# A change to a kernel

A Trainium2 kernel in Tile. Each change is traced through the code before it is run; then its result is given, and at the end why.

## The inputs

From the reference program:

~~~python
D_MODEL = 1024
BATCH = 1
SEQ = 1024
DEPTH = 1
DEC_BATCH = 8
DEC_SEQ = 1
PAST_LEN = 8192
PAGE_SIZE = 128
MIX_WIDTH = D_MODEL
POOL_WIDTH = MIX_WIDTH // 2
POOL_WINDOWS = (2, 4, 8, 16)
POOL_GROUPS = len(POOL_WINDOWS)
POOL_GROUP_WIDTH = POOL_WIDTH // POOL_GROUPS
POOL_BUF = max(POOL_WINDOWS) - 1
GLA_WIDTH = MIX_WIDTH - POOL_WIDTH
GLA_HEADS = 4
GLA_DV = GLA_WIDTH // GLA_HEADS
GLA_DK = GLA_DV // 2
GLA_KEY_WIDTH = GLA_HEADS * GLA_DK
GLA_GATE_RANK = 16
GLA_GATE_NORM = 16.0
GLA_CHUNK = 64
MEM_TOKENS = 256
MEM_HEADS = 4
MEM_HEAD_DIM = D_MODEL // MEM_HEADS
D_FF = 4 * D_MODEL
EPS = 1e-6
SPLITS = (POOL_WIDTH, POOL_WIDTH + GLA_KEY_WIDTH, POOL_WIDTH + 2 * GLA_KEY_WIDTH,
          POOL_WIDTH + 2 * GLA_KEY_WIDTH + GLA_WIDTH, POOL_WIDTH + 2 * GLA_KEY_WIDTH + 2 * GLA_WIDTH)
IN_COLS = POOL_WIDTH + 2 * GLA_KEY_WIDTH + 2 * GLA_WIDTH + GLA_GATE_RANK
kernel_name = 'hybrid_pool_gla_memxattn_step'
~~~

The reference program's inputs, by name, type and shape:

~~~text
x_prompt: float32 [1, 1024, 1024]
x_sample: float32 [8, 1, 1024]
state_pool: float32 [1, 8, 15, 512]
state_gla: float32 [1, 8, 4, 64, 128]
cache_mem_k: float32 [1, 8, 256, 4, 256]
cache_mem_v: float32 [1, 8, 256, 4, 256]
mem_prompt: float32 [1, 256, 1024]
norm_mix_g: float32 [1, 1024]
w_in: float32 [1, 1024, 2064]
w_forget_up: float32 [1, 16, 256]
b_forget: float32 [1, 256]
w_pool: float32 [1, 4, 128, 128]
pool_scale: float32 [1, 512]
gla_norm_g: float32 [1, 4, 128]
w_out: float32 [1, 1024, 1024]
mem_norm_g: float32 [1, 1024]
w_km: float32 [1, 1024, 1024]
w_vm: float32 [1, 1024, 1024]
norm_mem_g: float32 [1, 1024]
w_qm: float32 [1, 1024, 1024]
w_om: float32 [1, 1024, 1024]
norm_ffn_g: float32 [1, 1024]
w_up: float32 [1, 1024, 4096]
w_down: float32 [1, 4096, 1024]
norm_final_g: float32 [1024]
~~~

## The kernel

This version passes the check below. Parts that the changes do not touch are left out, as marked.

~~~python
from contextlib import ExitStack
import concourse.bass as bass
import concourse.tile as tile
from concourse import mybir
from concourse.masks import make_identity
from concourse._compat import with_exitstack
F32 = mybir.dt.float32
F32R = mybir.dt.float32r
AF = mybir.ActivationFunctionType
ALU = mybir.AluOpType
AX = mybir.AxisListType
PSUM = bass.MemoryType.PSUM
DRAM = bass.MemoryType.DRAM
P = 128
D = 1024
KC = D // P
TP = 1024
NB = 8
NT = TP + NB
NG = 3
GS = NT // NG
POOL_W = (2, 4, 8, 16)
NBUF = 15
GH = 4
DK = 64
DV = 128
NCH = TP // P
MT = 256
MC = MT // P
MH = 4
MD = 256
FF = 4096
FC = 4
FB = FF // (FC * P)
HA = 512
HB = NT - HA
# ... lines 37 to 46 stand in the diff
ATTN = ("g0 ..... V00 N ... k0 g1 ........ q0 g2 .. q1 .. S00 .... T00 g3 . S01 ..... C00 T01 s00 V04 . s02 . s06 "
        "s04 g4 .. k1 q2 C01 .. w0 z0 S10 .... q3 g5 p00 k2 S11 p01 q4 . s12 T10 .. s16 .. C10 s14 . T11 . x0 V10 "
        "s10 . g6 C11 q5 . s20 . w1 s24 .. z1 S20 p10 k3 V14 s26 .... T20 g7 .. S21 .... s22 . T21 . C20 q7 V20 q6 "
        "s32 S30 w2 V24 p11 C21 O0 .. s34 x1 z2 s30 T30 S31 p20 V30 C30 p21 s36 w3 T31 . x2 V34 z3 p30 ... C31 p31 "
        "x3 ..")
@with_exitstack
def body(ctx, tc, a, o):
    nc = tc.nc
    V, A, G, PE, SY = nc.vector, nc.scalar, nc.gpsimd, nc.tensor, nc.sync
    const = ctx.enter_context(tc.tile_pool(name="const", bufs=1))
    S = ctx.enter_context(tc.tile_pool(name="S", bufs=19))
    dr = ctx.enter_context(tc.tile_pool(name="dr", bufs=1, space=DRAM))
    tmp = ctx.enter_context(tc.tile_pool(name="tmp", bufs=4))
    front = ctx.enter_context(ExitStack())
    sm = front.enter_context(tc.tile_pool(name="sm", bufs=2))
    wp = front.enter_context(tc.tile_pool(name="wp", bufs=2))
    front_p = ctx.enter_context(ExitStack())
    mp = front_p.enter_context(tc.tile_pool(name="mp", bufs=2, space=PSUM))
    accp = front_p.enter_context(tc.tile_pool(name="accp", bufs=2, space=PSUM))
    BANKS = NG
    def slot(shape, dt=F32, name="slot"):
        return S.tile(shape, dt, tag="s", name=name)
    def T(name, n=NT):
        return tmp.tile([P, n], F32, tag="t", name=name)
    def f(x):
        return x.bitcast(F32)
    def g3(x):
# ... lines 74 to 87 stand in the diff
            pt = mp.tile([P, 4, P], F32, tag="m", name="ptg")
            PE.transpose(pt[:, 0, :n], grow, ident[:n, :n])
            V.tensor_copy(out=gcol, in_=pt[:, 0, :n])
        return turn
    gains_turn = gains("mem_norm_g")
    mem = slot([P, MC, D], F32, "mem")
    for c in range(MC):
        SY.dma_start(mem[:, c, :], a["mem_prompt"][0, c * P:(c + 1) * P, :])
    ident = const.tile([P, P], F32, name="ident")
    make_identity(nc, ident)
    ones = const.tile([P, P], F32R, name="ones")
    V.memset(f(ones), 1.0)
    expb = const.tile([P, 1], F32, name="expb")
    V.memset(expb, -0.5 * LN_SHIFT * LN2)
    mask = const.tile([P, P], F32, name="mask")
    V.memset(mask, 1.0)
    G.affine_select(out=mask, in_=mask, compare_op=ALU.is_ge, fill=0.0, base=0, pattern=[[1, P]], channel_multiplier=-1)
    icnt = const.tile([P, 16], F32, name="icnt")
    G.iota(icnt, pattern=[[1, 16]], base=1, channel_multiplier=0, allow_small_or_imprecise_dtypes=True)
    V.reciprocal(out=icnt, in_=icnt)
    NR = NB * NBUF
    selw = const.tile([P, 4, NB], F32, name="selw")
    for gi, w in enumerate(POOL_W):
        V.memset(selw[:, gi, :], 1.0 / w)
        G.affine_select(out=selw[:, gi, :], in_=selw[:, gi, :], compare_op=ALU.is_ge, fill=0.0,
                        base=-(16 - w), pattern=[[-NBUF, NB]], channel_multiplier=1)
        G.affine_select(out=selw[:, gi, :], in_=selw[:, gi, :], compare_op=ALU.is_ge, fill=0.0,
                        base=NBUF - 1, pattern=[[NBUF, NB]], channel_multiplier=-1)
    sel2 = const.tile([2 * NB, NB], F32, name="sel2")
    sel2b = const.tile([2 * NB, NB], F32, name="sel2b")
    for t, r in ((sel2, 0), (sel2b, NB)):
        V.memset(t, 1.0)
        G.affine_select(out=t, in_=t, compare_op=ALU.is_equal, fill=0.0, base=-r, pattern=[[-1, NB]],
                        channel_multiplier=1)
    V.tensor_tensor(out=sel2, in0=sel2, in1=sel2b, op=ALU.add)
    gains_turn()
    def split(dst_hi, dst_lo, src, scale=None, eng=None):
        if scale is None:
            A.copy(out=dst_hi, in_=src)
            (eng or V).tensor_tensor(out=dst_lo, in0=src, in1=f(dst_hi), op=ALU.subtract)
        else:
            A.activation(out=dst_hi, in_=src, func=AF.Copy, scale=scale)
            V.scalar_tensor_tensor(out=dst_lo, in0=src, scalar=scale, in1=f(dst_hi), op0=ALU.mult, op1=ALU.subtract)
    def two(t):
        return t[:, 0, :], t[:, 1, :]
    def load_w(src, name):
        n = src.shape[1]
        K = src.shape[0] // P
        sv = src.rearrange("(k p) c -> p k c", p=P)
        out = []
        for k in range(0, K, 4):
            raw = wp.tile([P, 4, n], F32, tag="raw", name=name, bufs=3)
            SY.dma_start(raw, sv[:, k:k + 4, :])
            hi = wp.tile([P, 4, n], F32R, tag="whi", name=name + "h", bufs=3)
            lo = wp.tile([P, 4, n], F32R, tag="wlo", name=name + "l", bufs=3)
            split(hi, lo, raw)
            out += [(hi[:, i, :], lo[:, i, :]) for i in range(4)]
        return out
    ALL = [(g * GS, g * GS + GS) for g in range(NG)]
    HALVES = [[(0, HA)], [(HA, HA + HB // 2), (HA + HB // 2, NT)]]
    def gemm_steps(src, X, name, cols=ALL):
        W = src if isinstance(src, list) else load_w(src, name)
        acc = accp.tile([P, BANKS, 512], F32, tag="acc", name="acc")
        yield acc[:, :len(cols), :cols[0][1] - cols[0][0]]
        for k in range(len(W)):
            hi, lo = W[k]
            for i, (w, j) in enumerate(((hi, 0), (hi, 1), (lo, 0))):
                for g, (c0, c1) in enumerate(cols):
                    PE.matmul(acc[:, g, :c1 - c0], w, X[k][j][:, c0:c1],
                              start=(k == 0 and i == 0), stop=(k == len(W) - 1 and i == 2))
            yield
    def gemm_chunk(src, X, name):
        it = gemm_steps(src, X, name)
        acc = next(it)
        for _ in it:
            pass
        return acc
    going = []
    def begin(src, X, name, n, done, *args, cols=ALL):
        assert not going
        it = gemm_steps(src, X, name, cols)
        going.append((it, next(it), [n], done, args))
    def step():
        it, acc, n, done, args = going[0]
        next(it)
        n[0] -= 1
        if n[0] == 0:
            going.clear()
            done(acc, *args)
    def rsqrt_(out, v, t):
        A.activation(out=t, in_=v, func=AF.Ln, scale=2.0 ** -LN_SHIFT)
        A.activation(out=out, in_=t, func=AF.Exp, scale=-0.5, bias=expb[:out.shape[0]])
        A.activation(out=t, in_=out, func=AF.Square)
        V.tensor_tensor(out=t, in0=t, in1=v, op=ALU.mult)
        A.activation(out=t, in_=t, func=AF.Copy, scale=-0.5, bias=1.5)
        V.tensor_tensor(out=out, in0=out, in1=t, op=ALU.mult)
    tn = sm.tile([P, 3, NCH + 1], F32, tag="tn", name="tn", bufs=1)
    V.memset(tn, 1.0)
    def spread(out, col, n):
        for t0 in range(0, n, 512):
            pt = mp.tile([P, 512], F32, tag="m", name="ptr")
            for t in range(t0, min(t0 + 512, n), P):
                m = min(P, n - t)
                dg = sm.tile([P, P], F32, tag="k05", name="dg")
                V.tensor_scalar(out=dg[:m, :m], in0=ident[:m, :m], scalar1=col[:m, t // P:t // P + 1], scalar2=None,
                                op0=ALU.mult)
                PE.matmul(pt[:, t - t0:t - t0 + m], f(ones)[:m], dg[:m, :m], start=True, stop=True)
            m = min(512, n - t0)
            A.copy(out=out[:, t0:t0 + m], in_=pt[:, :m])
    def tokens_rsqrt():
        V.tensor_scalar(out=tn[:, 1, :], in0=tn[:, 0, :], scalar1=1.0 / D, scalar2=EPS, op0=ALU.mult, op1=ALU.add)
        rsqrt_(tn[:, 0, :], tn[:, 1, :], tn[:, 2, :])
    def tokens_sum(ss, name):
        pt = accp.tile([P, BANKS, 512], F32, tag="acc", name="pts")
        for g in range(NG):
            PE.matmul(pt[:, g, :GS], f(ones), ss[:, g * GS:(g + 1) * GS], start=True, stop=True)
        v, t = T("v"), T("vt")
        r = sm.tile([P, NT], F32, tag="rbc", name=name, bufs=1)
        V.tensor_scalar(out=g3(v), in0=pt[:, :, :GS], scalar1=1.0 / D, scalar2=EPS, op0=ALU.mult, op1=ALU.add)
        rsqrt_(r, v, t)
        rr.append(r)
    def tokens_spread(name):
        r = sm.tile([P, NT], F32, tag="rbc", name=name, bufs=1)
        spread(r, tn[:, 0, :], NT)
        rr.append(r)
    rr = []
    class SumSq:
        def __init__(self):
            self.ss = T("ss")
            self.n = 0
        def add(self, x):
            if self.n == 0:
                A.activation(out=self.ss, in_=x, func=AF.Square)
            else:
                sq = T("sq")
                A.activation(out=sq, in_=x, func=AF.Square)
                eng = V if self.n == KC - 1 else G
                eng.tensor_tensor(out=self.ss, in0=self.ss, in1=sq, op=ALU.add)
            self.n += 1
    w_in = a["w_in"][0]
    UC, QC, KCC, VC, GC = 0, 4, 6, 8, 12
    mkT_d = dr.tile([P, KC, MT], F32, name="mkT_d")
    mv_d = dr.tile([P, MC, D], F32, name="mv_d")
    xd = dr.tile([KC, P, NT], F32, name="xd")
    mn = [slot([P, KC, MT], F32R, "mn%d" % j) for j in range(2)]
    mr = sm.tile([P, 3, MC], F32, tag="mr", name="mr", bufs=1)
    rm = sm.tile([P, MT], F32, tag="k1", name="rm")
    WK, H, FW, xt = {}, [], [], []
    def k_load(c):
        w = WK[c] = slot([P, 2, KC, P], F32R, "wk")
        src = a["w_km"][0][:, c * P:(c + 1) * P].rearrange("(k p) c -> p k c", p=P)
        for i in range(2):
# ... lines 240 to 246 stand in the diff
            SY.dma_start(t, a["x_prompt"][0, i * 2 * P:(i + 1) * 2 * P, :].rearrange("(c p) d -> p c d", p=P))
        else:
            t = slot([NB, D], F32, "xs")
            SY.dma_start(t, a["x_sample"][:, 0, :])
        xt.append(t)
    def x_square(i):
        if i < 4:
            for j in range(2):
                A.activation(out=T("junk", D), in_=xt[i][:, j, :], func=AF.Square,
                             accum_out=tn[:, 0, 2 * i + j:2 * i + j + 1])
        else:
            A.activation(out=T("junk", D)[:NB], in_=xt[i], func=AF.Square, accum_out=tn[:NB, 0, NCH:])
    def mem_square():
        for c in range(MC):
            A.activation(out=T("junk", D), in_=mem[:, c, :], func=AF.Square, accum_out=mr[:, 0, c:c + 1])
        V.tensor_scalar(out=mr[:, 0, :], in0=mr[:, 0, :], scalar1=1.0 / D, scalar2=EPS, op0=ALU.mult, op1=ALU.add)
        rsqrt_(mr[:, 1, :], mr[:, 0, :], mr[:, 2, :])
    def mem_turn(c):
        for k in range(0, KC, 4):
            pt = mp.tile([P, 4, P], F32, tag="m", name="ptm")
            for kk in range(4):
                PE.transpose(pt[:, kk, :], mem[:, c, (k + kk) * P:(k + kk + 1) * P], ident)
            ms = slice(c * P, (c + 1) * P)
            mg = T("mg", 4 * P).rearrange("p (k n) -> p k n", k=4)
            V.tensor_tensor(out=mg, in0=pt, in1=gv["mem_norm_g"][:, k:k + 4].unsqueeze(2).broadcast_to([P, 4, P]),
# ... lines 272 to 278 stand in the diff
                PE.matmul(acc[:, 0, :MT], w[:, x, k, :], mn[y][:, k, :], start=(k == 0 and q == 0),
                          stop=(k == KC - 1 and q == 2))
        WK[c] = acc
    def k_scale(c):
        V.tensor_tensor(out=mkT[:, c, :], in0=WK.pop(c)[:, 0, :MT], in1=rm, op=ALU.mult)
    def k_turn(c):
        pt = mp.tile([P, 2, MT], F32, tag="m", name="ptk")
        for m in range(MC):
            PE.transpose(pt[:, 0, m * P:(m + 1) * P], mkT[:, c, m * P:(m + 1) * P], ident)
        A.copy(out=mk_tok[:, :, c * P:(c + 1) * P], in_=pt[:, 0, :].rearrange("p (m n) -> p m n", m=MC))
    def x_chunk(k):
        xT = T("xT")
        acc = accp.tile([P, BANKS, 512], F32, tag="acc", name="ptx")
        for t in range(NCH):
            PE.transpose(acc[:, t // 4, (t % 4) * P:(t % 4 + 1) * P], xt[t // 2][:, t % 2, k * P:(k + 1) * P], ident)
        PE.transpose(acc[:, 2, :NB], xt[4][:, k * P:(k + 1) * P], ident[:NB, :NB])
        V.tensor_copy(out=xT, in_=acc.rearrange("p g n -> p (g n)")[:, :NT])
        h = slot([P, 2, NT], F32R, "h%d" % k)
        split(h[:, 0, :], h[:, 1, :], xT, g_mix[:, k:k + 1])
        A.dma_start(xd[k], xT)
        H.append(two(h))
    def f_load():
        fraw = sm.tile([P, KC, 16], F32, tag="k05", name="fraw")
        with nc.allow_non_contiguous_dma(reason="16 columns"):
            SY.dma_start(fraw, w_in[:, 2048:2064].rearrange("(k p) c -> p k c", p=P))
        for k in range(0, KC, 4):
            t = sm.tile([P, 4, P], F32R, tag="k2", name="fw")
            V.memset(f(t), 0.0)
            split(t[:, :, 0:16], t[:, :, 16:32], fraw[:, k:k + 4, :])
            FW.extend(t[:, i, :] for i in range(4))
    def f_part(k):
        if k == 0:
            FW.append(accp.tile([P, BANKS, 512], F32, tag="acc", name="accf"))
        for j in range(2):
            for g in range(NG):
                PE.matmul(FW[KC][:, g, :GS], FW[k], H[k][j][:, g * GS:(g + 1) * GS],
                          start=(k == 0 and j == 0), stop=(k == KC - 1 and j == 1))
    def run(steps):
        for w in steps.split():
            if w[0] == ".":
                for _ in w:
                    step()
            else:
                STEPS[w[0]](*map(int, w[1:]))
    STEPS = {'l': k_load, 'x': x_load, 'q': x_square, 'S': mem_square, 'm': mem_turn, 'K': k_chunk, 'e': k_scale,
# ... lines 324 to 336 stand in the diff
    SY.dma_start(mkT_d, mkT)
    SY.dma_start(o["mk"][0, 0].rearrange("(c p) h d -> p c (h d)", p=P), mk_tok)
    misc = slot([P, 2 * NT], F32, "misc")
    vst = misc[:NB, 256:768]
    sp, pout = misc[:NR, 768:1280], misc[:NBUF + NB, 1280:1792]
    wfu = misc[:32, 1792:2048]
    flow = T("flow")
    V.tensor_tensor(out=g3(flow[:32]), in0=acc[:32, :, :GS], in1=g3(r1[:32]), op=ALU.mult)
    for i in range(2):
        SY.dma_start(wfu[16 * i:16 * i + 16], a["w_forget_up"][0])
    SY.dma_start(sp, a["state_pool"][0].rearrange("b j c -> (b j) c"))
    for b in range(NB):
        SY.dma_start(o["pool_s"][0, b, 0:NBUF - 1, :], sp[b * NBUF + 1:(b + 1) * NBUF, :])
    w_down = a["w_down"][0].rearrange("(j k p) c -> p j k c", j=2, p=P)
    UK = FF // (4 * P)
    wsd = {n: dr.tile([KC, P, UK, P], F32, name="wsd" + n) for n in "21"}
    def down_sums(u):
        m, k0 = u // 4, 4 * (u % 4)
        ws = slot([P, 3, 4, P], F32, "ws")
        for x, (i, j) in enumerate(((1, 0), (0, 0), (1, 1))):
            c0 = (i * KC // 2 + m) * P
            SY.dma_start(ws[:, x], w_down[:, j, k0:k0 + 4, c0:c0 + P])
        for x, n in enumerate("21"):
            V.tensor_tensor(out=ws[:, x], in0=ws[:, x], in1=ws[:, 2], op=ALU.add)
            SY.dma_start(wsd[n][u // 2][:, k0 % UK:k0 % UK + 4, :], ws[:, x])
    sums = list(range(2 * KC))
    def win(c, name):
        acc = gemm_chunk(w_in[:, c * P:(c + 1) * P], H, name)
        down_sums(sums.pop(0))
        return acc
    Z = slot([P, 2, NT], F32, "Z")
    Y = slot([P, 2, NT], F32, "Y")
    fs = sm.tile([P, 2, NB], F32, tag="fs", name="fs", bufs=1)
    ce = sm.tile([P, 2, NCH, 2], F32, tag="ce", name="ce", bufs=1)
    em = sm.tile([P, 2, NCH], F32, tag="em", name="em", bufs=1)
    elm = sm.tile([P, 2, NCH], F32, tag="elm", name="elm", bufs=1)
    el = sm.tile([P, 2, NCH], F32, tag="el", name="el", bufs=1)
    E1, E2 = Y, Z
    def forget():
        keep = T("keep", TP)
        V.memset(keep, 1.0)
        V.memset(keep.rearrange("p (n t) -> p n t", t=64)[:, :, 0:1], 0.0)
        for p in range(2):
            acc = accp.tile([P, BANKS, 512], F32, tag="acc", name="accz")
            for g in range(NG):
                PE.matmul(acc[:, g, :GS], wfu[:, p * P:(p + 1) * P], flow[:32, g * GS:(g + 1) * GS], start=True, stop=True)
            V.tensor_scalar(out=g3(Z[:, p, :]), in0=acc[:, :, :GS], scalar1=b_f[:, p:p + 1], scalar2=None, op0=ALU.add)
        V.scalar_tensor_tensor(out=Y, in0=Z, scalar=-1.0, in1=Z, op0=ALU.mult, op1=ALU.max)
        A.activation(out=Y, in_=Y, func=AF.Exp, scale=-1.0)
        A.activation(out=Y, in_=Y, func=AF.Ln, bias=1.0)
        V.scalar_tensor_tensor(out=Z, in0=Z, scalar=0.0, in1=Y, op0=ALU.min, op1=ALU.subtract)
        A.activation(out=fs, in_=Z[:, :, TP:], func=AF.Exp, scale=1.0 / 16)
        for q in range(2):
            V.tensor_tensor_scan(Y[:, q, :TP], keep, Z[:, q, :TP], 0.0, ALU.mult, ALU.add)
        zb = Y[:, :, :TP].rearrange("p q (n two t) -> p q n two t", t=64, two=2)
        V.tensor_copy(out=ce, in_=zb[:, :, :, :, 63])
        for q in range(2):
            V.tensor_tensor(out=zb[:, q, :, 0, :], in0=zb[:, q, :, 0, :],
                            in1=ce[:, q, :, 0:1].broadcast_to([P, NCH, 64]), op=ALU.subtract)
        A.activation(out=em, in_=ce[:, :, :, 0], func=AF.Exp, scale=1.0 / 16)
        A.activation(out=elm, in_=ce[:, :, :, 1], func=AF.Exp, scale=1.0 / 16)
        V.tensor_tensor(out=el, in0=em, in1=elm, op=ALU.mult)
        A.activation(out=E2[:, :, :TP], in_=Y[:, :, :TP], func=AF.Exp, scale=-1.0 / 16)
        A.activation(out=E1[:, :, :TP], in_=Y[:, :, :TP], func=AF.Exp, scale=1.0 / 16)
    PAD = 16
    PL = [slot([P, 2, NT], F32, "pl%d" % i) for i in range(2)]
    win_s = sm.tile([P, 4, NB], F32, tag="wins", name="win_s", bufs=1)
    ul = sm.tile([P, 4, NBUF + NB], F32, tag="ul", name="ul", bufs=1)
    def pool_in(gi):
        acc = win(UC + gi, "wu")
        U = T("U", PAD + NT)
        V.memset(U[:, :PAD], 0.0)
        V.tensor_tensor(out=g3(U[:, PAD:]), in0=acc, in1=g3(r1), op=ALU.mult)
        V.tensor_copy(out=ul[:, gi, :], in_=U[:, PAD + TP - NBUF:PAD + NT])
        return U
    def pool_win(gi, U):
        w = POOL_W[gi]
        s_, n, i = U, 1, 0
        ab = [T("W%d" % i, PAD + NT) for i in range(min(2, gi + 1))]
        while n < w:
            d_ = ab[i % 2]
            lo_ = 2 * n - 1
            G.tensor_tensor(out=d_[:, lo_:PAD + TP], in0=s_[:, lo_:PAD + TP], in1=s_[:, lo_ - n:PAD + TP - n], op=ALU.add)
            s_, n, i = d_, 2 * n, i + 1
        pl = PL[gi // 2][:, gi % 2, :]
        V.scalar_tensor_tensor(out=pl[:, w - 1:TP], in0=s_[:, PAD + w - 1:PAD + TP], scalar=1.0 / w,
                               in1=U[:, PAD + w - 1:PAD + TP], op0=ALU.mult, op1=ALU.subtract)
        V.tensor_tensor(out=pl[:, :w - 1], in0=s_[:, PAD:PAD + w - 1], in1=icnt[:, :w - 1], op=ALU.mult)
        V.tensor_tensor(out=pl[:, :w - 1], in0=pl[:, :w - 1], in1=U[:, PAD:PAD + w - 1], op=ALU.subtract)
        V.scalar_tensor_tensor(out=pl[:, TP:NT], in0=U[:, PAD + TP:PAD + NT], scalar=1.0 / w - 1.0, in1=win_s[:, gi, :],
                               op0=ALU.mult, op1=ALU.add)
    M = [None] * KC
    def pool_out(gi):
        ptp = mp.tile([P, 4, P], F32, tag="m", name="ptp")
        PE.transpose(ptp[:NBUF + NB, 0, :], ul[:, gi, :], ident)
        V.tensor_copy(out=pout[:, gi * P:(gi + 1) * P], in_=ptp[:NBUF + NB, 0, :])
        pr = slot([P, 2, NT], F32R, "pr")
        split(pr[:, 0, :], pr[:, 1, :], PL[gi // 2][:, gi % 2, :])
        w2 = wpool[gi]
        acc = accp.tile([P, BANKS, 512], F32, tag="acc", name="accp")
        for q, (x, y) in enumerate(((0, 0), (0, 1), (1, 0))):
            for g in range(NG):
                PE.matmul(acc[:, g, :GS], w2[x], pr[:, y, g * GS:(g + 1) * GS], start=(q == 0), stop=(q == 2))
        t = slot([P, 2, NT], F32R, "mp%d" % gi)
        split(g3(t[:, 0, :]), g3(t[:, 1, :]), acc[:, :, :GS], psc[:, gi:gi + 1])
        M[gi] = two(t)
    kinv, qd = [], []
    ks = sm.tile([P, 2, NB], F32, tag="ks", name="ks", bufs=1)
    qs = sm.tile([P, 2, NB, 2], F32, tag="qs", name="qs", bufs=1)
    V.memset(qs, 0.0)
    def keys(p):
        if p == 0:
            kinv.append(slot([P, 2, TP], F32, "kinv"))
        acc = win(KCC + p, "wk")
        t = T("kt")
        V.tensor_tensor(out=g3(t), in0=acc, in1=g3(r1), op=ALU.mult)
        G.tensor_tensor(out=kinv[0][:, p, :], in0=t[:, :TP], in1=E2[:, p, :TP], op=ALU.mult)
        V.tensor_copy(out=ks[:, p, :], in_=t[:, TP:])
    def queries(p):
        if p == 0:
            qd.append(slot([P, 2, TP], F32, "qd"))
        acc = win(QC + p, "wq")
        t = T("qt")
        V.scalar_tensor_tensor(out=g3(t), in0=acc, scalar=DK ** -0.5, in1=g3(r1), op0=ALU.mult, op1=ALU.mult)
        G.tensor_tensor(out=qd[0][:, p, :], in0=t[:, :TP], in1=E1[:, p, :TP], op=ALU.mult)
        for i in range(2):
            r = slice(64 * i, 64 * i + 64)
            V.tensor_copy(out=qs[r, p, :, i], in_=t[r, TP:])
    gt = []
    def gates(h):
        if h % 2 == 0:
            gt.append(slot([P, 2, NT], F32, "gt%d" % (h // 2)))
        acc = win(GC + h, "wg")
        t = T("g")
        e = T("ge")
        V.tensor_tensor(out=g3(t), in0=acc, in1=g3(r1), op=ALU.mult)
        A.activation(out=e, in_=t, func=AF.Exp, scale=-1.0)
        A.activation(out=e, in_=e, func=AF.Copy, bias=1.0)
        V.reciprocal(out=e, in_=e)
        V.scalar_tensor_tensor(out=gt[h // 2][:, h % 2, :], in0=t, scalar=g_gla[:, h:h + 1], in1=e,
                               op0=ALU.mult, op1=ALU.mult)
    vtok = []
    def values(h):
        if h == 0:
            vtok.extend(slot([P, 4, GH * DV], F32, "vtok%d" % i) for i in range(2))
        acc = win(VC + h, "wv")
        t = T("vt")
        V.tensor_tensor(out=g3(t), in0=acc, in1=g3(r1), op=ALU.mult)
        return t
    def values_turn(h, t):
        for i in range(2):
            pt = mp.tile([P, 4, P], F32, tag="m", name="ptv")
            for j in range(4):
                c = 4 * i + j
                PE.transpose(pt[:, j, :], t[:, c * P:(c + 1) * P], ident)
            A.copy(out=vtok[i][:, :, h * DV:(h + 1) * DV], in_=pt)
        pt = mp.tile([P, 4, P], F32, tag="m", name="ptvs")
        PE.transpose(pt[:NB, 0, :], t[:, TP:], ident)
        V.tensor_copy(out=vst[:, h * DV:(h + 1) * DV], in_=pt[:NB, 0, :])
    pts = mp.tile([P, 4, P], F32, tag="m", name="ptw")
    for gi in range(4):
        PE.matmul(pts[:, gi, :NB], sp[:, gi * P:(gi + 1) * P], selw[:NR, gi, :], start=True, stop=True)
    V.tensor_copy(out=win_s, in_=pts[:, :, :NB])
    U = pool_in(3)
    forget()
    pool_win(3, U)
    U = pool_in(2)
    pool_win(2, U)
    U = pool_in(1)
    pool_win(1, U)
    keys(0)
    keys(1)
    queries(0)
    queries(1)
    kinv, qd = kinv[0], qd[0]
    gates(0)
# ... lines 513 to 526 stand in the diff
    qzs = [zb_[:, 1, i, :].rearrange("p (q two n) -> p q two n", q=2, two=2) for i in range(2)]
    G.memset(zb_, 0.0)
    st_ = misc[:, 0:256].rearrange("p (q n) -> p q n", q=2)
    V.memset(st_, 0.0)
    stz = sm.tile([P, 2, 2, DV], F32, tag="zz", name="stz", bufs=1)
    V.memset(stz, 0.0)
    Mo = [[slot([P, 2, NT], F32R, "mo%d%d" % (i, j)) for j in range(2)] for i in range(2)]
    for h in range(GH):
        M[4 + h] = (Mo[h // 2][0][:, h % 2, :], Mo[h // 2][1][:, h % 2, :])
    GA, GK, GO = {}, {}, {}
    def half(h):
        return h // 2, slice(64 * (h % 2), 64 * (h % 2) + 64)
    def gla1(c):
        cs = slice(c * P, (c + 1) * P)
        acc = GA[c] = accp.tile([P, BANKS, 512], F32, tag="acc", name="accg")
        qz = qzs[c % 2]
        for i in range(2):
            r = slice(64 * i, 64 * i + 64)
            G.tensor_copy(out=qz[r, :, i, :], in_=qd[r, :, cs])
        pss = acc[:, 0, :].rearrange("p (h n) -> p h n", h=GH)
        for p in range(2):
            PE.transpose(acc[:, 2, p * P:(p + 1) * P], kinv[:, p, cs], ident)
        kt = GK[c] = sm.tile([P, 2 * P], F32, tag="k1", name="ktok")
        A.copy(out=kt, in_=acc[:, 2, :2 * P])
        for p in range(2):
            PE.matmul(pss[:, 2 * p:2 * p + 2, :], kinv[:, p, cs], qz[:, p], start=True, stop=True)
        sb = sbufs[c % 2]
        V.tensor_tensor(out=sb[:64], in0=pss[:64], in1=mask[:64].unsqueeze(1).broadcast_to([64, GH, P]), op=ALU.mult)
        V.tensor_tensor(out=sb[64:, :, 64:], in0=pss[64:, :, 64:],
                        in1=mask[64:, 64:].unsqueeze(1).broadcast_to([64, GH, 64]), op=ALU.mult)
    def gla2(c):
        cs = slice(c * P, (c + 1) * P)
        acc, kt, sb = GA[c], GK.pop(c), sbufs[c % 2]
        vt = vtok[c // 4][:, c % 4, :]
        psu = acc[:, 2, 2 * P:].rearrange("p (q n) -> p q n", q=2)
        for h in range(GH):
            p, r = half(h)
            PE.matmul(psu[r, p, :], kt[:, h * DK:(h + 1) * DK], vt[:, h * DV:(h + 1) * DV], start=True, stop=True)
        for h in range(GH):
            p, r = half(h)
            V.tensor_scalar(out=stz[r, p, h % 2, :], in0=st_[r, p, :], scalar1=em[r, p, c:c + 1], scalar2=None,
                            op0=ALU.mult)
        pso = acc[:, 1, :].rearrange("p (h n) -> p h n", h=GH)
        for p in range(2):
            PE.matmul(pso[:, 2 * p:2 * p + 2, :], qd[:, p, cs], stz[:, p], start=True, stop=False, skip_group_check=True)
            for h in (2 * p, 2 * p + 1):
                PE.matmul(pso[:, h, :], sb[:, h, :], vt[:, h * DV:(h + 1) * DV], start=False, stop=True,
                          skip_group_check=True)
        for p in range(2):
            u = sm.tile([P, DV], F32, tag="k05", name="u")
            V.tensor_scalar(out=u, in0=psu[:, p, :], scalar1=elm[:, p, c:c + 1], scalar2=None, op0=ALU.mult)
            V.scalar_tensor_tensor(out=st_[:, p, :], in0=st_[:, p, :], scalar=el[:, p, c:c + 1], in1=u,
                                   op0=ALU.mult, op1=ALU.add)
    def gla3(c):
        acc = GA.pop(c)
        pso = acc[:, 1, :].rearrange("p (h n) -> p h n", h=GH)
        ob = GO[c] = sm.tile([P, GH, P], F32, tag="k2", name="ob")
        rn = sm.tile([P, 3, GH], F32, tag="rn", name="rn")
        for h in range(GH):
            A.activation(out=ob[:, h, :], in_=pso[:, h, :], func=AF.Square, accum_out=rn[:, 0, h:h + 1])
        V.tensor_scalar(out=rn[:, 0, :], in0=rn[:, 0, :], scalar1=1.0 / DV, scalar2=EPS, op0=ALU.mult, op1=ALU.add)
        rsqrt_(rn[:, 1, :], rn[:, 0, :], rn[:, 2, :])
        for h in range(GH):
            A.activation(out=ob[:, h, :], in_=pso[:, h, :], func=AF.Copy, scale=rn[:, 1, h:h + 1])
    def gla4(c):
        cs = slice(c * P, (c + 1) * P)
        ob = GO.pop(c)
        pto = mp.tile([P, GH, P], F32, tag="m", name="ptog")
        for h in range(GH):
            PE.transpose(pto[:, h, :], ob[:, h, :], ident)
        om = sm.tile([P, GH, P], F32, tag="k2", name="om")
        for i in range(2):
            V.tensor_tensor(out=om[:, 2 * i:2 * i + 2, :], in0=pto[:, 2 * i:2 * i + 2, :], in1=gt[i][:, :, cs], op=ALU.mult)
            split(Mo[i][0][:, :, cs], Mo[i][1][:, :, cs], om[:, 2 * i:2 * i + 2, :])
    mv_out = {}
    def mv_unit(n):
        c, k0 = n // 4, 2 * (n % 4)
        if k0 == 0:
            mv_out["acc"] = mp.tile([P, MC, 256], F32, tag="m", name="accv")
        acc = mv_out["acc"]
        raw = wp.tile([P, 2, 256], F32, tag="raw", name="wvm", bufs=3)
        SY.dma_start(raw, a["w_vm"][0][k0 * P:(k0 + 2) * P, c * 256:(c + 1) * 256].rearrange("(k p) c -> p k c", p=P))
        hi = wp.tile([P, 2, 256], F32R, tag="whi", name="wvmh", bufs=3)
        lo = wp.tile([P, 2, 256], F32R, tag="wlo", name="wvml", bufs=3)
        split(hi, lo, raw)
# ... lines 612 to 625 left out
    def sample_state(*ps):
# ... lines 627 to 629 left out
        for p in ps:
# ... lines 631 to 635 left out
            for b in range(NB):
                V.tensor_scalar(out=vb[:, b, :], in0=vb[:, b, :], scalar1=ks[:, p, b:b + 1], scalar2=None, op0=ALU.mult)
# ... lines 638 to 640 left out
    def sample_out():
        pto = mp.tile([P, 2, NB, 2], F32, tag="m", name="pto")
# ... lines 643 to 646 left out
        V.tensor_copy(out=osm[:, 0].rearrange("p (q h) b -> p q h b", q=2), in_=pto.rearrange("p q b h -> p q h b"))
        A.activation(out=osm[:, 1], in_=osm[:, 0], func=AF.Square)
        ptn = mp.tile([P, GH, NB], F32, tag="m", name="ptn")
        PE.matmul(ptn, f(ones), osm[:, 1], start=True, stop=True)
        V.tensor_scalar(out=osm[:, 1], in0=ptn, scalar1=1.0 / DV, scalar2=EPS, op0=ALU.mult, op1=ALU.add)
        rsqrt_(osm[:, 2], osm[:, 1], osm[:, 3])
        V.tensor_tensor(out=osm[:, 0], in0=osm[:, 0], in1=osm[:, 2], op=ALU.mult)
        for i in range(2):
            hh = slice(2 * i, 2 * i + 2)
            V.tensor_tensor(out=osm[:, 0, hh], in0=osm[:, 0, hh], in1=gt[i][:, :, TP:], op=ALU.mult)
            split(Mo[i][0][:, :, TP:], Mo[i][1][:, :, TP:], osm[:, 0, hh])
# ... lines 658 to 661 left out
    X0 = {}
    def x0_load(c):
        X0[c] = T("x0")
        SY.dma_start(X0[c], xd[c])
    def out_done(acc, c, i):
        if c not in X0:
# ... lines 668 to 670 left out
        x0 = X0.pop(c)
        V.tensor_tensor(out=g3(x0), in0=acc, in1=g3(x0), op=ALU.add)
        SY.dma_start(xd[c], x0)
# ... lines 674 to 676 left out
        split(h[:, 0, :], h[:, 1, :], x0, g_nm[:, c:c + 1])
        if c == 0:
            ss1.append(SumSq())
        ss1[0].add(x0)
        HM.append(two(h))
    units = list(range(16))
    STEPS = {'a': gla1, 'b': gla2, 'n': gla3, 't': gla4, 'm': lambda: mv_unit(units.pop(0)), 'P': pool_out,
             'o': out_half, 'v': lambda: values_turn(3, t), 's': sample_state, 'x': sample_out}
# ... lines 685 to 698 left out
        V.tensor_reduce(out=mx[:rows, :n], in_=ps, op=ALU.max, axis=AX.X, negate=True)
# ... lines 700 to 702 left out
        V.reciprocal(out=su[:rows, :n], in_=su[:rows, :n])
        for i in range(n):
            V.tensor_scalar(out=p[:, i, :], in0=p[:, i, :], scalar1=su[:rows, i:i + 1], scalar2=None, op0=ALU.mult)
    pz = sm.tile([P, 2, NB, MC, 2 * NB], F32R, tag="zz", name="pz", bufs=1)
# ... lines 707 to 722 left out
    def sample_p(h):
        pts = mp.tile([P, 2, MT], F32, tag="m", name="ptss")
        for m in range(MC):
            PE.transpose(pts[:NB, 0, m * P:(m + 1) * P], ssc[:, h, m * NB:(m + 1) * NB], ident)
        pss = sm.tile([NB, 1, MT], F32, tag="k1", name="pss")
# ... lines 728 to 730 left out
    def load_kv(h):
        kvr = tmp.tile([P, 2, 2, MT], F32, tag="t", name="kvr")
        SY.dma_start(kvr[:, 0], mkT_d[:, 2 * h:2 * h + 2, :])
        SY.dma_start(kvr[:, 1], mv_d[:, :, h * MD:(h + 1) * MD])
        KV[h] = slot([P, 2, 2, 2, MT], F32R, "kv")
        split(KV[h][:, 0], KV[h][:, 1], kvr)
    SV, SP = {}, {}
    def sample_v4(h, *b4s):
        for b4 in b4s:
# ... lines 740 to 743 left out
            for bb in (0, 2):
                vs = SV[h, b4 + bb] = slot([P, 2, 2, MC, MD], F32R, "vs")
                for b in range(2):
                    split(vs[:, 0, b], vs[:, 1, b], vt[:, bb + b])
    def sample_pt(h):
        pss = SP.pop(h)
        pzf = pz[h % 2].rearrange("p b m r -> p (b m r)")
        ptt = mp.tile([P, 2, MT], F32, tag="m", name="ptt")
# ... lines 752 to 758 left out
    def sample_pv(h, part):
        if part == 0:
            SP[h] = mp.tile([P, 2, MT], F32, tag="m", name="psv")
# ... lines 762 to 772 left out
        V.tensor_copy(out=cs_, in_=psv[:2 * NB, 0, :])
        ptc = mp.tile([P, 2, MT], F32, tag="m", name="ptc")
# ... lines 775 to 777 left out
        V.tensor_copy(out=VS[h], in_=ptc[:, :, :NB])
    def queries_mem(c):
        begin(a["w_qm"][0][:, c * P:(c + 1) * P], HM, "wqm", KC, queries_done, c)
    def queries_done(acc, c):
        t = T("qm")
        V.scalar_tensor_tensor(out=g3(t), in0=acc, scalar=MD ** -0.5, in1=g3(rr[-1]), op0=ALU.mult, op1=ALU.mult)
        qh = slot([P, 2, NT], F32R, "q%d" % c)
        split(qh[:, 0, :], qh[:, 1, :], t)
        Q.append(two(qh))
        qsm[c] = sm.tile([P, NB], F32, tag="qsm", name="qsm")
        V.tensor_copy(out=qsm[c], in_=t[:, TP:])
    qsm = {}
    def sample_q(c):
        pt = mp.tile([P, 4, P], F32, tag="m", name="ptq")
        PE.transpose(pt[:NB, 0, :], qsm.pop(c), ident)
        qt = sm.tile([NB, P], F32, tag="k05", name="qt")
        V.tensor_copy(out=qt, in_=pt[:NB, 0, :])
        SY.dma_start(qdr[c // 2, :, (c % 2) * P:(c % 2 + 1) * P], qt)
    C, PP, PT = {}, {}, {}
    def scores(h, tt):
        acc = accp.tile([P, BANKS, 512], F32, tag="acc", name="accsc")
# ... lines 799 to 807 left out
        pp = tmp.tile([P, 4, MT], F32, tag="t", name="pp")
        softmax_rows(pp, av, 4, "p")
        PP[h, tt] = pp
    def turn(h, tt):
        pp = PP.pop((h, tt))
        pT = PT[h, tt] = slot([P, 2, MC, 512], F32R, "pT")
        for m in range(MC):
            pt = mp.tile([P, 4, P], F32, tag="m", name="ptpp")
            for i in range(4):
                PE.transpose(pt[:, i, :], pp[:, i, m * P:(m + 1) * P], ident)
            split(pT[:, 0, m, :], pT[:, 1, m, :], pt.rearrange("p i n -> p (i n)"))
    def context(h, tt):
        pT = PT.pop((h, tt))
        acc = accp.tile([P, BANKS, 512], F32, tag="acc", name="accpv")
# ... lines 822 to 827 left out
        for j in range(2):
# ... lines 829 to 832 left out
            split(hi[:, ts_], lo[:, ts_], acc[:, j, :])
    def sample_ctx(h):
        for j in range(2):
            hi, lo = C[2 * h + j]
            split(hi[:, TP:], lo[:, TP:], VS[h][:, j, :])
    STEPS = {'g': queries_mem, 'N': lambda: tokens_sum(ss1.ss, "r2"), 'q': sample_q, 'k': load_kv, 'S': scores,
# ... lines 839 to 849 left out
    def ctx_done(acc, c, half):
# ... lines 851 to 856 left out
        xg = x.rearrange("p (g n) -> p g n", g=acc.shape[1])
        V.tensor_tensor(out=xg, in0=acc, in1=xg, op=ALU.add)
# ... lines 859 to 861 left out
        else:
            sq = T("sq2")[:, cs]
            A.activation(out=sq, in_=x, func=AF.Square)
            eng = V if c == KC - 1 else G
            eng.tensor_tensor(out=ss2[:, cs], in0=ss2[:, cs], in1=sq, op=ALU.add)
    def norm(half):
        if not r3:
            r3.append(sm.tile([P, NT], F32, tag="rbc", name="r3", bufs=1))
        pt = accp.tile([P, BANKS, 512], F32, tag="acc", name="pts3")
# ... lines 871 to 875 left out
        V.tensor_scalar(out=v.rearrange("p (g n) -> p g n", g=len(cols)), in0=pt[:, :len(cols), :n // len(cols)],
                        scalar1=1.0 / D, scalar2=EPS, op0=ALU.mult, op1=ALU.add)
# ... lines 878 to 880 left out
        V.scalar_tensor_tensor(out=x, in0=x, scalar=g_ffn[:, c:c + 1], in1=r3[0][:, TH[half]],
                               op0=ALU.mult, op1=ALU.mult)
# ... lines 883 to 887 left out
    def t_split(name, kk, src):
# ... lines 889 to 891 left out
        n = src.shape[1]
        split(t[:, kk % 2, 0, :n], t[:, kk % 2, 1, :n], src)
# ... lines 894 to 898 left out
    def t_rest(kk):
# ... lines 900 to 903 left out
        t = T("t1")[:, :HB]
        V.tensor_tensor(out=t[:, :HA], in0=b12[:, :HA], in1=b11, op=ALU.subtract)
        V.tensor_copy(out=t[:, HA:], in_=b12[:, HA:])
        t_split("5", kk, t)
        t_split("3", kk, b22)
        t = T("t3")[:, :HB]
        V.tensor_tensor(out=t, in0=b22, in1=b12, op=ALU.subtract)
        t_split("7", kk, t)
        V.tensor_tensor(out=t[:, :HA], in0=t[:, :HA], in1=b11, op=ALU.add)
        t_split("6", kk, t)
        V.tensor_tensor(out=t[:, :HA], in0=t[:, :HA], in1=b21, op=ALU.subtract)
        t_split("4", kk, t[:, :HA])
    def w_split(src):
        hi = wp.tile([P, HK, P], F32R, tag="whi", name="wuph", bufs=3)
        lo = wp.tile([P, HK, P], F32R, tag="wlo", name="wupl", bufs=3)
        split(hi, lo, src)
# ... lines 920 to 932 left out
        A.activation(out=t, in_=t, func=AF.Relu)
        A.activation(out=t, in_=t, func=AF.Square)
    def first_products(m):
        acc = accp.tile([P, BANKS, 512], F32, tag="acc", name="acc12")
        product([(acc[:, 0, :HA], 0, HA)], load_w(w_up_block(0, 0, m), "wup"), "1")
        if m % 4 == 0:
            P1.append(slot([P, 4, HB], F32, "p1"))
            G.memset(P1[-1][:, :, HA:], 0.0)
        p1, c11 = P1[-1][:, m % 4, :HA], T("c11", HA)
        A.copy(out=p1, in_=acc[:, 0, :HA])
        product([(acc[:, 1, :HA], 0, HA)], load_w(w_up_block(0, 1, m), "wup"), "2")
        V.tensor_tensor(out=c11, in0=acc[:, 1, :HA], in1=p1, op=ALU.add)
        relu2(c11)
        A.dma_start(fd["2"][m], c11)
    def other_products(m):
# ... lines 948 to 956 left out
        s1 = wp.tile([P, HK, P], F32, tag="raw", name="s1", bufs=3)
        V.tensor_tensor(out=s1, in0=w4[:, 2], in1=w4[:, 3], op=ALU.add)
        V.tensor_tensor(out=w4[:, 2], in0=w4[:, 0], in1=w4[:, 2], op=ALU.subtract)
        V.tensor_tensor(out=w4[:, 0], in0=s1, in1=w4[:, 0], op=ALU.subtract)
        V.tensor_tensor(out=w4[:, 1], in0=w4[:, 1], in1=w4[:, 0], op=ALU.subtract)
# ... lines 962 to 965 left out
        va, ta = both(accp.tile([P, BANKS, 512], F32, tag="acc", name="acc67"))
        product(ta, w_split(w4[:, 0]), "6")
        V.tensor_tensor(out=g2(c12), in0=va, in1=g2(p1), op=ALU.add)
        vc, tc_ = both(accp.tile([P, BANKS, 512], F32, tag="acc", name="acc53"))
        product(tc_, w_split(s1), "5")
        A.copy(out=g2(c22), in_=vc)
        d = mp.tile([P, 512], F32, tag="m", name="acc4")
        product([(d, 0, HA)], w_split(w4[:, 3]), "4")
        G.memset(b11[:, HA:], 0.0)
        SY.dma_start(b11[:, :HA], fd["2"][m])
        product(ta, w_split(w4[:, 2]), "7", first=False)
        V.tensor_tensor(out=g2(u3), in0=va, in1=g2(p1), op=ALU.add)
        V.tensor_tensor(out=c22, in0=u3, in1=c22, op=ALU.add)
        V.tensor_tensor(out=u3[:, :HA], in0=u3[:, :HA], in1=d, op=ALU.subtract)
        product(tc_, w_split(w4[:, 1]), "3", first=False)
        V.tensor_tensor(out=g2(c12), in0=vc, in1=g2(c12), op=ALU.add)
# ... lines 982 to 986 left out
        f7, f1, f3 = w[:, :HA], w[:, HB:2 * HB], w[:, 2 * HB:3 * HB]
        V.tensor_tensor(out=f7, in0=b21, in1=b22[:, :HA], op=ALU.add)
        G.dma_start(fd["7"][m], f7)
        V.tensor_tensor(out=f1, in0=b11, in1=b22, op=ALU.add)
        G.dma_start(fd["1"][m], f1)
        V.tensor_tensor(out=b21, in0=b21, in1=b11[:, :HA], op=ALU.subtract)
        G.dma_start(fd["4"][m], b21)
        relu2(b12)
        V.tensor_tensor(out=f3, in0=b12, in1=b22, op=ALU.subtract)
        G.dma_start(fd["3"][m], f3)
        V.tensor_tensor(out=b12, in0=b12, in1=b11, op=ALU.add)
        G.dma_start(fd["6"][m], b12)
    run(ATTN)
    front_p.close()
    mp = ctx.enter_context(tc.tile_pool(name="mpd", bufs=2, space=PSUM, reuse_waits="tile"))
    accp = ctx.enter_context(tc.tile_pool(name="accpd", bufs=3, space=PSUM, reuse_waits="tile"))
    BANKS = 2
# ... lines 1004 to 1020 left out
    def factor_split(n, t):
        ff = slot([P, 2, 2, t.shape[2]], F32R, "F" + n)
        split(ff[:, 0], ff[:, 1], t)
# ... lines 1024 to 1031 left out
    sm = ctx.enter_context(tc.tile_pool(name="smd", bufs=2, reuse_waits="tile"))
    wp = ctx.enter_context(tc.tile_pool(name="wpd", bufs=2, reuse_waits="tile"))
# ... lines 1034 to 1044 left out
    def factor(n, j):
        w = width(n)
        if n == "2":
            t = wp.tile([P, 2, w], F32, tag="raw", name="fac2", bufs=4)
# ... lines 1049 to 1052 left out
    def down_w(n, blocks, op, m, q, keep=False):
# ... lines 1054 to 1059 left out
        raw = []
        for b in blocks or [None]:
            raw.append(wp.tile([P, UK, P], F32, tag="raw", name="wdn", bufs=4))
# ... lines 1063 to 1066 left out
            SY.dma_start(raw[-1], src)
        if op is not None:
            V.tensor_tensor(out=raw[0], in0=raw[0], in1=raw[1], op=op)
        split(hi, lo, raw[0])
# ... lines 1071 to 1080 left out
    def down_acc(n):
        if width(n) == HA:
            acc = mp.tile([P, 512], F32, tag="m", name="accd")
            return acc, [(acc, 0, HA)]
        acc = accp.tile([P, 2, 512], F32, tag="acc", name="accd2")
        return acc[:, :, :HB // 2], [(acc[:, g, :HB // 2], g * HB // 2, (g + 1) * HB // 2) for g in range(2)]
    def down_add(acc, outs, m):
        for i, j, op in outs:
            if len(acc.shape) == 2:
# ... lines 1090 to 1101 left out
    def finish(t):
        n = min(P, NT - t * P)
        pt = accp.tile([P, 2, 512], F32, tag="acc", name="pty")
# ... lines 1105 to 1108 left out
        A.activation(out=y, in_=pt[:n], func=AF.Square, accum_out=sc[:, 0:1])
        V.tensor_scalar(out=sc[:, 1:2], in0=sc[:, 0:1], scalar1=1.0 / D, scalar2=EPS, op0=ALU.mult, op1=ALU.add)
        rsqrt_(sc[:, 2:3], sc[:, 1:2], sc[:, 3:4])
        V.scalar_tensor_tensor(out=y, in0=pt[:n], scalar=sc[:, 2:3], in1=gfin[:n], op0=ALU.mult, op1=ALU.mult)
        SY.dma_start(rows(t), y)
    def x2_load(i, j, m):
        if m == 0:
            X[i, j] = slot([P, MD_, HB], F32, "x%d%d" % (i, j))
            if j == 0:
                G.memset(X[i, j][:, :, HA:], 0.0)
# ... lines 1119 to 1143 left out
        acc, to = down_acc(n)
# ... lines 1145 to 1152 left out
    def last_part(g, m):
        acc = mp.tile([P, 512], F32, tag="m", name="accl")[:, :HA // 2]
# ... lines 1155 to 1158 left out
        V.tensor_tensor(out=x, in0=x, in1=acc, op=ALU.add)
# ... lines 1160 to 1170 left out
    last = [accp.tile([P, 2, 512], F32, tag="acc", name="ptl") for _ in range(2)]
# ... lines 1172 to 1182 left out
    end = mp.tile([P, 4, P], F32, tag="m", name="ptend")
# ... lines 1184 to 1186 left out
    V.tensor_scalar(out=sc[:, 1, :2], in0=sc[:, 0, :2], scalar1=1.0 / D, scalar2=EPS, op0=ALU.mult, op1=ALU.add)
# ... lines 1188 to 1197 left out
_INS = ['x_prompt', 'x_sample', 'state_pool', 'state_gla', 'cache_mem_k', 'cache_mem_v', 'mem_prompt',
        'norm_mix_g', 'w_in', 'w_forget_up', 'b_forget', 'w_pool', 'pool_scale', 'gla_norm_g', 'w_out',
        'mem_norm_g', 'w_km', 'w_vm', 'norm_mem_g', 'w_qm', 'w_om', 'norm_ffn_g', 'w_up', 'w_down', 'norm_final_g']
# ... lines 1201 to 1211 left out
def kernel(**inputs):
# ... lines 1213 to 1215 left out
    nc = build({n: inputs[n].shape for n in _INS})
    r = run_bass_kernel_spmd(nc, [arrays], core_ids=[0])
    return tuple(r.results[0][f"out_{n}"] for n, _ in _OUTS)
~~~

## The check

Each version is built for the chip and then run in the instruction-level simulator with its race detector on. The run must end, and the outputs must be finite and agree with the reference within bounds. A version can fail by a data race, a semaphore race, a deadlock, NaN or inf, wrong values, a read of memory that it has not written, or a refusal by the build. The simulator fills memory that was never written with NaN and refuses most reads of bytes that still belong to an earlier tile. Tile gives a tile its slot at its first write; tiles of one tag take their slots in the order in which the code first writes them, while other ready work may be reordered; a deadlock over slots is found when the kernel is built. The race detector takes semaphore waits and drains, with what follows from them, as order. Queue order serves between TensorE's matmuls and transposes, except in the row-tile case below; on another engine it does not order a compute instruction's write after an earlier compute instruction's read, whatever the distance. It also counts as data races, when nothing orders them, two engines on one PSUM bank and 32-partition quadrant, reads included; two matmuls from different row tiles of one tiling mode into one bank and quadrant; and two Pool instructions in which different Q7 cores both read or both write the same 16 partitions, the cores being counted from each operand's start partition. A wait on an engine's compute instruction covers its earlier compute instructions. Most reads of SBUF or PSUM bytes last written under another tensor's name are refused, padding included.

## Change 1, to the kernel above

~~~diff
--- before.py
+++ after.py
@@ -37,10 +37,10 @@
 EPS = 1e-6
 LN_SHIFT = 44
 LN2 = 0.6931471805599453
-START_A = "m0 l1 m1 l0 x0 x1 x2"
-START_B = "l2 K0 S q0 R x3 K1 x4 K2 l3 e0 t0 e1 l4 L q1 e2 t1"
-START_C = ("q2 X0 X1 l5 K3 X2 X3 q4 f0 K4 K5 e3 e4 e5 l6 t2 X4 q3 f1 K6 t4 f2 N l7 K7 f3 f4 X5 e7 X6 f5 t3 t7 r f6 e6 "
-           "t5 X7 t6 f7")
+START_A = "m0 m1 l0 l1 l2 x0"
+START_B = "K0 S l3 x1 K1 R l4 K2 x2 K3 e0 e1 l5 x3"
+START_C = ("e2 K4 l6 x4 e3 q0 K5 t0 l7 e4 t1 K6 q1 e5 t2 K7 L q2 t3 e6 X0 q3 e7 X1 t4 X2 q4 N t5 f0 X3 f1 t6 X4 f2 t7 "
+           "X5 f3 r X6 f4 f5 X7 f6 f7")
 GLA = ("P0 m a0 P2 v b0 m n0 m P3 m m P1 o0 m a1 t0 a2 . b1 n1 . m b2 a3 . m n2 m s0 s1 . b3 o1 m ... t1 n3 m m . "
        "o2 a4 t2 b4 t3 . n4 m ... a5 o3 m b5 .... n5 a6 o4 b6 t4 t5 m . n6 . a7 x . m . b7 o5 ... n7 . o6 .... t6 "
        "o7 . t7 ...")
@@ -74,14 +74,14 @@
         return x.rearrange("p (g n) -> p g n", g=NG)
     A.preload_act_table_set("natural_log_exp_and_others")
     gv = {}
-    def gains(*names):
+    def gains(*names, eng=SY):
         rows = [a[nm][0] if nm == "gla_norm_g" else a[nm][0].rearrange("(c p) -> c p", p=P) for nm in names]
         n = sum(r.shape[0] for r in rows)
         grow = sm.tile([n, P], F32, tag="k05", name="grow")
         gcol = const.tile([P, n], F32, name="gcol" + names[0])
         i = 0
         for nm, r in zip(names, rows):
-            SY.dma_start(grow[i:i + r.shape[0]], r)
+            eng.dma_start(grow[i:i + r.shape[0]], r)
             gv[nm] = gcol[:, i:i + r.shape[0]]
             i += r.shape[0]
         def turn():
@@ -240,7 +240,7 @@
             ks = slice(4 * i, 4 * i + 4)
             raw = wp.tile([P, 4, P], F32, tag="raw", name="wkm", bufs=3)
             SY.dma_start(raw, src[:, ks])
-            split(w[:, 0, ks], w[:, 1, ks], raw, eng=(V, G)[i])
+            split(w[:, 0, ks], w[:, 1, ks], raw)
     def x_load(i):
         if i < 4:
             t = slot([P, 2, D], F32, "xt%d" % i)
@@ -272,7 +272,10 @@
                             op=ALU.mult)
             split(mn[0][:, k:k + 4, ms], mn[1][:, k:k + 4, ms], mg)
     def k_chunk(c):
-        acc = mp.tile([P, 2, MT], F32, tag="m", name="acck")
+        if c in (2, 3):
+            acc = accp.tile([P, BANKS, 512], F32, tag="acc", name="acck3")
+        else:
+            acc = mp.tile([P, 2, MT], F32, tag="m", name="acck")
         w = WK.pop(c)
         for k in range(KC):
             for q, (x, y) in enumerate(((0, 0), (0, 1), (1, 0))):
@@ -324,13 +327,13 @@
              't': k_turn, 'X': x_chunk, 'L': f_load, 'f': f_part, 'R': lambda: spread(rm, mr[:, 1, :], MT),
              'N': tokens_rsqrt, 'r': lambda: tokens_spread("r1")}
     run(START_A)
-    gains_turn = gains("norm_mix_g", "norm_mem_g", "norm_ffn_g", "b_forget", "pool_scale", "gla_norm_g")
-    gains_turn()
+    gains_turn = gains("norm_mix_g", "norm_mem_g", "norm_ffn_g", "b_forget", "pool_scale", "gla_norm_g", eng=A)
     g_mix, g_nm, g_ffn = gv["norm_mix_g"], gv["norm_mem_g"], gv["norm_ffn_g"]
     b_f, psc, g_gla = gv["b_forget"], gv["pool_scale"], gv["gla_norm_g"]
     mkT = slot([P, KC, MT], F32, "mkT")
     mk_tok = slot([P, MC, D], F32, "mk_tok")
     run(START_B)
+    gains_turn()
     run(START_C)
     acc = FW[KC]
     r1 = rr.pop()
@@ -513,14 +516,14 @@
     t = values(0)
     gates(1)
     values_turn(0, t)
+    gates(2)
     t = values(1)
+    gates(3)
+    values_turn(1, t)
+    t = values(2)
     U = pool_in(0)
-    values_turn(1, t)
+    values_turn(2, t)
     pool_win(0, U)
-    gates(2)
-    t = values(2)
-    gates(3)
-    values_turn(2, t)
     t = values(3)
     zb_ = slot([P, 2, 2, 4 * P], F32, "zb")
     sbufs = [zb_[:, 0, i, :].rearrange("p (h n) -> p h n", h=GH) for i in range(2)]
~~~

### Trace

1. The hunks, in the diff's order.
 - START_A, START_B, START_C: the order of steps `m`, `l`, `x`, `K`, `e`, `t`, `S`, `R`, `L`, `q`, `N`, `X`, `f`, `r`. This touches tag "s" (19 slots), PSUM tags "m" (2 slots) and "acc" (2 slots), and sm tags "k05" and "k1".
 - `gains(*names, eng=SY)`: the issuing queue of the gain loads into `grow` (tag "k05").
 - `k_load`: `split` loses `eng=(V, G)[i]`, so the low half's subtraction is always on VectorE.
 - `k_chunk`: for c = 2 and 3 the accumulator comes from `accp` instead of `mp`.
 - `gains_turn()` for the second gain group moves from before START_B to after it, with its loads on the ScalarE queue.
 - The win block: `gates(2)`, `gates(3)`, `values(2)`, `values_turn(1, t)` and `pool_in(0)` are reordered.

2. Tag "s", 19 slots. First writes run: mem, mn0, mn1, wk0, wk1, wk2, xt0 (7), wk3, xt1, wk4, xt2 (11), mkT at e0 (12), wk5, xt3, wk6, xt4 (16), mk_tok at t0 (17), wk7 (18), h0 (19). Tile h1 is the twentieth and needs a free slot. By then K0 to K7 stand before X0 in the code, and wk0 to wk7 have no reader after their K step. mem is also done after S and m1. None of those readers needs an h tile, so eight h tiles fit: mn0, mn1, mkT, mk_tok, five xt and eight h make 17. No fault here.

3. Gains. `eng.dma_start(grow[...], r)` with eng=A is a plain load from the ScalarE queue, and the Trainium skill's DMA page lists SP and ACT as the HWDGE issuers, so the operand is legal. Names g_mix, b_f and the rest are slices of `gcol`, written by `V.tensor_copy(out=gcol, ...)` in the turn. The first reader is `split(..., g_mix[:, k:k + 1])` in X0, which is in START_C, after the moved `gains_turn()`. Written before read.
 Tag "k05" has 2 slots: this `grow` stays live from its load through START_B, and R's two `dg` tiles must share the other slot in turn. Each `dg` is read by one matmul, so `dg` 1 needs only that `dg` 0's matmul has run. That alone makes no cycle.

4. `split(w[:, 0, ks], w[:, 1, ks], raw)`: `(eng or V)` gives V. Operands are SBUF fp32 and the F32R tile viewed through f(), the same as for i=0 earlier. The shapes are unchanged, and it closes.

5. `k_chunk`'s new branch. `accp.tile([P, BANKS, 512])` with BANKS = 3, and `acc[:, 0, :MT]` is the first 256 columns of bank 0, one group per bank, started by `start=(k == 0 and q == 0)`. `k_scale` reads `WK.pop(c)[:, 0, :MT]`, the same view for both kinds. For K2 and K3 the two "acc" slots are both taken until e2 and e3. The next "acc" user is X0, after e2 and e3 in START_C, and they need only `rm` and the accumulators. The indices are right. Banks: 2 slots of 3 plus 2 slots of 1 give 8, unchanged.

6. Tag "m" with `bufs=2`, followed through START_B: "K0 S l3 x1 K1 R l4 K2 x2 K3 e0 e1 l5 x3".
 - m0 and m1 use `ptm` tiles, each read by one `V.tensor_tensor` into `mg`, so both slots drain.
 - K0: c = 0 is not in (2, 3), so `acc = mp.tile([P, 2, MT], F32, tag="m", name="acck")`. First slot. `WK[0] = acc`, live until e0.
 - K1: c = 1 is not in (2, 3) either. Second slot, live until e1.
 - R: `spread(rm, mr[:, 1, :], MT)`. With n = 256 it runs one outer trip, t0 = 0, and does `pt = mp.tile([P, 512], F32, tag="m", name="ptr")`. It is the third live tile of a tag with two slots. Its first write is the matmul `PE.matmul(pt[:, t - t0:t - t0 + m], f(ones)[:m], dg[:m, :m], ...)`.
 Question: can K0's or K1's slot be released without R having run?

7. Who releases them. The only reader of the K0 accumulator is `V.tensor_tensor(out=mkT[:, c, :], in0=WK.pop(c)[:, 0, :MT], in1=rm, op=ALU.mult)` with c = 0, and for K1 the same line with c = 1. Both take `in1=rm`. `rm` is filled only by R's final `A.copy(out=out[:, t0:t0 + m], in_=pt[:, :m])`, which reads `ptr`. So:
 - `ptr`'s first write waits for the slot of acck 0 or acck 1;
 - that slot waits for e0 or e1;
 - e0 and e1 wait for `rm`;
 - `rm` waits for the copy out of `ptr`.
 The cycle is closed.

8. Can reordering break it? Tiles of one tag are first written in code order, so `ptr` cannot be placed ahead of K1's accumulator. It would need R before K1, as in the old START_B "K0 S q0 R x3 K1", where K0 holds one slot and `ptr` takes the other. In the new string K1 stands before R. K2 and K3 using `accp` lowers the pressure from four accumulators, but two in "m" already fill it. Moving `e0` earlier would not serve either, since it reads `rm`. The diff's context prints the 'R' entry, and `mp`'s `bufs=2` is printed. The deciding lines are all visible.

9. The rest, briefly. In START_C, K4 and K5 take both "m" slots before t0's `ptk`, whose slot comes from e4, later in the code. But e4 needs only K4's accumulator and `rm`, not t0, so that wait is one-way. t0 reads `mkT[:, 0]` and e4 writes `mkT[:, 4]`, disjoint columns.
 The win block keeps each `t = values(h)` ahead of its `values_turn(h, t)`: values(0), turn 0, values(1), turn 1, values(2), pool_in(0), turn 2. `U` from `pool_in(0)` goes to `pool_win(0, U)` with no other assignment between. Each `down_sums` pops in order, one per `win`, with the same 16 calls. The order shift there changes no data.

10. Weighing. The indices, gains and slot count of "s" hold. The slot cycle over PSUM tag "m" (acck 0, acck 1, `ptr`) is independent of timing: it holds on every schedule, and it sits in the first part of the kernel. A deadlock over slots is found when the kernel is built, so the forecast is a deadlock, met before any output value could be wrong.

Verdict before the run: it deadlocks (chance of passing: 4 in 100).

### Result

The version deadlocked.

~~~text
DeadlockException: Deadlock detected!
Tile pz_4259 (needed by I-4260, InstMemset from kernel.py::710) is waiting for a slot of tag 'zz' of pool 'sm' (bufs=1); all of that tag's slots are held by stz_2479.
Tile dg_283 (needed by I-284, InstTensorScalarPtr from kernel.py::192) is waiting for a slot of tag 'k05' of pool 'sm' (bufs=2); all of that tag's slots are held by dg_280, grow_197.
Tile ptr_279 (needed by I-282, InstMatmult from kernel.py::194) is waiting for a slot of tag 'm' of pool 'mp' (bufs=2); all of that tag's slots are held by acck_207, acck_254.
Tile ptx_528 (needed by I-529, InstMatmult from kernel.py::296) is waiting for a slot of tag 'acc' of pool 'accp' (bufs=2); all of that tag's slots are held by acck3_296, acck3_323.
Tile wkm_395 (needed by I-396, InstDMACopy from kernel.py::242) is waiting for a slot of tag 'raw' of pool 'wp' (bufs=3); all of that tag's slots are held by wkm_351, wkm_355, wkm_391.
If the tiles on a line above must be live at the same time, raise bufs= for their tag or give some of them another tag.
  line 1219, in kernel: nc = build({n: inputs[n].shape for n in _INS})
  line 1212, in build: with tile.TileContext(nc) as tc:
~~~

## Trying a fix

Steps 6 to 8 found it: ptr_279 is refused tag 'm' (bufs=2), held by acck_207 from K0 and acck_254 from K1. START_B must let R use a slot before K1. The dg_283 line follows: dg_280 awaits ptr_279's matmul, grow_197 the later turn.

~~~diff
--- before.py
+++ after.py
@@ -39,5 +39,5 @@
 LN2 = 0.6931471805599453
 START_A = "m0 m1 l0 l1 l2 x0"
-START_B = "K0 S l3 x1 K1 R l4 K2 x2 K3 e0 e1 l5 x3"
+START_B = "K0 S l3 x1 R K1 l4 K2 x2 K3 e0 e1 l5 x3"
 START_C = ("e2 K4 l6 x4 e3 q0 K5 t0 l7 e4 t1 K6 q1 e5 t2 K7 L q2 t3 e6 X0 q3 e7 X1 t4 X2 q4 N t5 f0 X3 f1 t6 X4 f2 t7 "
            "X5 f3 r X6 f4 f5 X7 f6 f7")
~~~

With R ahead of K1, `ptr` takes the second "m" slot and gives it up after the copy into `rm`; then K1 and e0 can follow. The two `dg` tiles alternate beside `grow`, and `ptg` comes after e0 and e1. Slot totals do not grow. What remains is a hidden fault: t0 taking "m" while K4 and K5 hold it, which e4 should free, or the reordered win block, whose peak in "s" looks unchanged. Chance of passing: 86 in 100.

The patched version passed the check.

The run confirms that with R ahead of K1 the build gets past the slots and the whole change passes the check; no hunk was tested alone, and the patched version was not run on a chip. The patch cures the fault and gives up only K1's place before R. "START_B must let R use a slot before K1" is too strong: taking K1's accumulator from `accp` would also leave `ptr` a slot.

## Why change 1 failed

A tile needs a free slot at its first write, and tiles of one tag get theirs in code order: the check's statement gives this rule. A tag is therefore stuck when all its slots are held and the release of each needs the tile that waits for one. Before the change R stood between K0 and K1, so the spread into `rm` found a free slot in `mp`.

On a chip. The build stops while the instructions are being ordered, so no program exists and nothing reaches a chip.

The trace in hindsight. The forecast of a deadlock was right. Steps 6 and 7 decided it and hold. Step 9 holds where K4 and K5 take both "m" slots before t0's `ptk`: START_C reads "e2 K4 l6 x4 e3 q0 K5 t0 l7 e4", and the wait is one-way, as the passing run bears out. The second `gains_turn()` tile `ptg` comes before them in tag "m" and is freed by its own copy. Step 2's count of 19 first writes up to h0 recounts. The failing run left the win block unsettled; the patched version keeps it and passed.

To carry over. When a step string or the pool of an accumulator changes, count the live tiles of each tag at every step, and check whether what releases them needs a later tile of that same tag, directly or through a tile of another tag.
